# A change to a kernel

A Trainium2 kernel in raw Bass. Each change is traced through the code before it is run; then its result is given, and at the end why.

## The inputs

From the reference program:

~~~python
D_MODEL = 1024
BATCH = 1
SEQ = 1024
DEPTH = 1
DEC_BATCH = 1
DEC_SEQ = 512
PAST_LEN = 128
HEAD_DIM = 64
DIFF_HEADS = 4
DIFF_QK_DIM = HEAD_DIM
DIFF_V_DIM = 2 * HEAD_DIM
GQA_HEADS = 8
GQA_KV_HEADS = 2
GQA_GROUP = GQA_HEADS // GQA_KV_HEADS
DIFF_WIDTH = DIFF_HEADS * DIFF_V_DIM
GQA_WIDTH = GQA_HEADS * HEAD_DIM
MIX_WIDTH = DIFF_WIDTH + GQA_WIDTH
COL_SIZES = (DIFF_HEADS * 2 * DIFF_QK_DIM,
             DIFF_HEADS * 2 * DIFF_QK_DIM,
             DIFF_HEADS * DIFF_V_DIM,
             GQA_HEADS * HEAD_DIM,
             GQA_KV_HEADS * HEAD_DIM,
             GQA_KV_HEADS * HEAD_DIM)
IN_COLS = sum(COL_SIZES)
SPLITS = [int(v) for v in np.cumsum(COL_SIZES)[:-1]]
ROPE_THETA = 500000.0
PARTIAL_ROPE_DIM = HEAD_DIM // 4
AXIAL_THETA = 10000.0
GRID_W = 64
Q_BLOCK = 128
N_MEM = 256
XATTN_HEADS = 4
XATTN_HEAD_DIM = D_MODEL // XATTN_HEADS
D_FF = 2816
CONV_WIDTH = 3
EPS = 1e-6
kernel_name = "hybrid_diff_gqa2d_memxattn_convffn_encoder"
def setup_inputs(seed: int = 0) -> dict:
    key = jax.random.key(seed)
    ks = jax.random.split(key, 26)
    f32 = jnp.float32
    def nrm(k, shape, scale):
        return jax.random.normal(k, shape, f32) * scale
    def gain(k, shape):
        return 1.0 + 0.02 * jax.random.normal(k, shape, f32)
    L = DEPTH
    return {
        "x_prompt": nrm(ks[0], (BATCH, SEQ, D_MODEL), 1.0),
        "x_sample": nrm(ks[1], (DEC_BATCH, DEC_SEQ, D_MODEL), 1.0),
        "mem_prompt": nrm(ks[2], (BATCH, N_MEM, D_MODEL), 1.0),
        "mem_sample": nrm(ks[3], (DEC_BATCH, N_MEM, D_MODEL), 1.0),
        "norm_mix_g": gain(ks[4], (L, D_MODEL)),
        "w_in": nrm(ks[5], (L, D_MODEL, IN_COLS), D_MODEL ** -0.5),
        "lambda_q1": nrm(ks[6], (L, DIFF_QK_DIM), 0.1),
        "lambda_k1": nrm(ks[7], (L, DIFF_QK_DIM), 0.1),
        "lambda_q2": nrm(ks[8], (L, DIFF_QK_DIM), 0.1),
        "lambda_k2": nrm(ks[9], (L, DIFF_QK_DIM), 0.1),
        "diff_subln_g": gain(ks[10], (L, DIFF_V_DIM)),
        "gqa_q_norm_g": gain(ks[11], (L, HEAD_DIM)),
        "gqa_k_norm_g": gain(ks[12], (L, HEAD_DIM)),
        "w_out": nrm(ks[13], (L, MIX_WIDTH, D_MODEL), MIX_WIDTH ** -0.5),
        "norm_xattn_g": gain(ks[14], (L, D_MODEL)),
        "norm_mem_g": gain(ks[15], (L, D_MODEL)),
        "w_xq": nrm(ks[16], (L, D_MODEL, D_MODEL), D_MODEL ** -0.5),
        "w_xkv": nrm(ks[17], (L, D_MODEL, 2 * D_MODEL), D_MODEL ** -0.5),
        "w_xo": nrm(ks[18], (L, D_MODEL, D_MODEL), D_MODEL ** -0.5),
        "norm_ffn_g": gain(ks[19], (L, D_MODEL)),
        "w_up": nrm(ks[20], (L, D_MODEL, 2 * D_FF), D_MODEL ** -0.5),
        "conv_w": nrm(ks[21], (L, CONV_WIDTH, 2 * D_FF), 0.5),
        "conv_b": nrm(ks[22], (L, 2 * D_FF), 0.02),
        "w_down": nrm(ks[23], (L, D_FF, D_MODEL), D_FF ** -0.5),
        "final_norm_g": gain(ks[24], (D_MODEL,)),
    }
def setup_inputs(seed=0):
    import zlib
    import numpy as np
    out = dict(_drawn_inputs(seed))
    spreads = {}
    factors = {'norm_mix_g': 2.926,
     'lambda_q1': 3.896,
     'lambda_k2': 8.0,
     'diff_subln_g': 4.718,
     'gqa_q_norm_g': 8.0,
     'gqa_k_norm_g': 8.0,
     'norm_xattn_g': 8.0,
     'norm_mem_g': 8.0,
     'norm_ffn_g': 5.308,
     'conv_b': 4.883,
     'final_norm_g': 2.858}
    for name, (base, spread) in spreads.items():
        noise = np.random.default_rng([zlib.crc32(name.encode()), seed]).standard_normal(out[name].shape)
        drawn = base * np.exp(spread * noise) if base else spread * noise
        out[name] = __import__('jax').numpy.asarray(drawn.astype(out[name].dtype))
    for name, factor in factors.items():
        out[name] = (out[name] * factor).astype(out[name].dtype)
    return out
~~~

## The kernel

This version passes the check below. Parts that the changes do not touch are left out, as marked.

~~~python
import itertools
import math
from collections import deque, namedtuple
from contextlib import ExitStack
import numpy as np
import concourse.bass as bass
from concourse import mybir
F32 = mybir.dt.float32
F32R = mybir.dt.float32r
ALU = mybir.AluOpType
ACT = mybir.ActivationFunctionType
AX = mybir.AxisListType
P = 128
D = 1024
KT = D // P
# ... lines 16 to 19 left out
N_MEM = 256
MEM_TOK = 2 * N_MEM
MT = MEM_TOK // P
HD = 64
DIFF_HEADS = 4
GQA_HEADS = 8
GQA_GROUPS = 2
X_HEADS = 4
# ... lines 28 to 30 left out
BANK = 512
# ... lines 32 to 42 left out
def make_constants(nc, ctx, block):
    ident = ctx.enter_context(nc.sbuf_tensor("ident", [P, P], F32))
# ... lines 45 to 51 left out
        nc.gpsimd.affine_select(out=ident[:, :], in_=ident[:, :], compare_op=ALU.not_equal, fill=1.0,
                                base=0, pattern=[[-1, P]], channel_multiplier=1).then_inc(made, 1)
        pool.wait_ge(made, 3)
    return ident, half, made
UNITS = [("diff", n) for n in range(DIFF_HEADS)] + [("gqa", n) for n in range(GQA_GROUPS)]
NU = len(UNITS)
PT = SEQS[0] // P
HSLOTS, PSLOTS, COLS = 3, 6, 16
# ... lines 60 to 66 stand in the diff
    length = {"diff": (17.0, 8.6), "gqa": (7.4, 4.3)}
    pairs, now, score, turn, tile = [], 140.0, 0, 0, 0
    bounds = []
    for u, (kind, _) in enumerate(UNITS):
        diff = kind == "diff"
        begin = now
        for seg, (t0, S) in enumerate(SEGS):
            for head in range(1 if diff else 4):
                for q in range(0, S // P, 2):
                    step = length[kind][seg] * (0.87 if u == NU - 1 else 1.0)
                    pairs.append(Pair(len(pairs), u, diff, seg, head, t0 + q * P, t0, S, S // (2 * P), score, turn, tile, now, step))
                    score += 4 if diff else 2
# ... lines 79 to 82 left out
    return pairs, bounds
HOP = {"PE": 0.4, "DVE": 0.08, "ACT": 0.08, "POOL": 0.1}
OVERLAP = {"PE": 0.0, "DVE": 0.08, "ACT": 0.1, "POOL": 0.03}
RING = {"turn": "lo", "qk_turn": "qk_lo", "sumsq": "sub_mean", "spread": "finish", "total": "mean"}
PATIENCE = {"PE": 0.03, "DVE": 0.23, "ACT": 0.36, "POOL": 0.23, "SP": 0.0}
SHIFT = {
    "dl": {"coef": -20.2, "combine": 6, "eps_r": 29.7, "exp": 3.9, "finish": 8.6, "hi": 7.7, "inverse": -50.1, "lo": 9, "max":
          19.8, "mix": 5.2, "out": 11.2, "score": 1.3, "spread": -12.7, "store": 5.4, "sub_mean": 2, "sub_rstd": 11, "sumsq":
          -72.3, "turn": -0.5},
    "ds": {"coef": -18.7, "combine": -16.4, "eps_r": -16.7, "exp": -3.3, "finish": -31.2, "hi": -6.7, "inverse": 43.7, "lo": 8.4,
          "max": -15.7, "mix": 5.1, "out": 7.2, "score": -5.6, "spread": -0.8, "store": 0.8, "sub_mean": 21.1, "sub_rstd": -38.7,
          "sumsq": -22.8, "turn": 1.8},
    "gl": {"exp": -5.7, "hi": -3.5, "inverse": -0.7, "lo": -21.9, "max": -3.2, "merge": -28.7, "mix": 1, "out": -2.2, "scale": 0.3,
          "score": -1.7, "store": 28.5, "turn": 0.4},
    "gs": {"exp": -4.8, "hi": -4, "inverse": -1.6, "lo": -1.4, "max": -4.5, "merge": -0.6, "mix": -36.7, "out": -2.9, "scale":
# ... lines 98 to 105 left out
    if kind in ("proj", "nat", "qk_turn", "qk_hi", "qk_lo", "v_split", "rope", "head_mean", "head_rstd", "head_norm", "turn_round", "rope_add"):
# ... lines 107 to 112 left out
        self.after = {}
    def put(self, engine, due, takes, kind, what, *after):
        rank = due + self.shift.get(stage_of(kind, what), {}).get(kind, 0.0) if self.shift else due
        self.steps[engine].setdefault(kind, []).append((due, rank, takes, what))
        self.after[kind, what] = (engine, [o for o in after if o])
# ... lines 118 to 169 left out
def plan(pairs, bounds):
    steps = Plan(RING, PATIENCE, OVERLAP, HOP, SHIFT)
    put = steps.put
# ... lines 173 to 178 left out
        h, part = i // 4, i % 4
# ... lines 180 to 218 left out
    for i in range(NU * NT):
# ... lines 220 to 228 left out
        for s in range(4):
            slices = [("w_split", (u, 2 * s)), ("w_split", (u, 2 * s + 1))] if t == 0 else []
            if s:
                bank = ("proj", (i, s - 1))
            elif 0 < i <= NT:
                bank = ("nat", (i - 2,)) if i >= 2 else ("mem_row_out", ())
            else:
                bank = ("nat", (i - 1,)) if i else None
# ... lines 237 to 240 left out
        done = begin + 3 * gap + 1.1
# ... lines 242 to 253 left out
        else:
            first = i == DIFF_HEADS * NT
# ... lines 256 to 281 left out
    for p in pairs:
# ... lines 283 to 286 left out
        tiles = p.unit * NT + (PT if long else NT) - 1
# ... lines 288 to 293 left out
                put("PE", b, by_seg(0.46, 0.23), "score", (p, n, qt, 0), ("qk_lo", (tiles,)), olds[0], *early)
# ... lines 295 to 302 left out
                    put("PE", b, by_seg(0.91, 0.46), "score", (p, n, qt, 0), slot, ("qk_lo", (tiles,)))
# ... lines 304 to 320 left out
        first = max(ready + 0.2, free)
        free = first + space * p.chunks + 1.05
        whole = ("combine", (p, p.score + 3)) if p.diff else ("scale", (p, p.score + 1))
        merged = None if prev is None else ("out", (prev,)) if prev.diff else ("merge", (prev,))
        for c in range(p.chunks):
            b = first + space * c
            older = (p, c - 2) if c >= 2 else (prev, prev.chunks + c - 2) if prev else None
            put("PE", b, 0.46, "turn", (p, c), whole, ("turn", (p, c - 1)) if c else None)
            put("ACT", b + 0.6, 0.6, "hi", (p, c), ("turn", (p, c)), ("mix", older) if older else None)
            put("DVE", b + 1.25, 0.69, "lo", (p, c), ("hi", (p, c)))
            put("PE", b + space + 0.05, 0.72 if p.diff else 0.5, "mix", (p, c), ("lo", (p, c)), ("mix", (p, c - 1)) if c else merged,
                ("v_split", (tiles,)), ("nat", (NT - 1,)) if p.no == 0 else None)
        b = first + space * (p.chunks + 1) + 0.3
        if p.diff:
            put("POOL", ready, 0.6, "eps_r", (p,), ("exp", (p, p.score + 2, 0)), ("sub_mean", (pairs[p.no - 2],)) if p.no >= 2 else None)
            put("ACT", b, 0.85, "out", (p,), ("mix", (p, p.chunks - 1)), ("spread", (prev,)) if prev else None)
            put("PE", b + 1.0, 0.3, "sumsq", (p,), ("out", (p,)))
            put("DVE", b + 1.6, 0.15, "sub_mean", (p,), ("sumsq", (p,)), ("eps_r", (p,)))
            put("POOL", b + 2.0, 1.4, "sub_rstd", (p,), ("sub_mean", (p,)))
            put("PE", b + 3.6, 0.5, "spread", (p,), ("sub_rstd", (p,)))
            put("DVE", b + 4.4, 0.45, "finish", (p,), ("spread", (p,)))
            put("SP", b + 5.0, 0.13, "store", (p,), ("finish", (p,)))
        else:
            put("ACT", b, 0.38, "out", (p,), ("mix", (p, p.chunks - 1)), merged)
# ... lines 345 to 347 left out
    before = [p for p in pairs if p.unit == NU - 2][-1]
    for k in range(KT):
        put("SP", begin + 2 + 3 * k, 0.5, "out_load", (k,), ("proj", (NU * NT - 1, 3)),
            ("mix", (before, before.chunks - 1)))
        for part in range(2):
            put("POOL", begin + 12 + 11 * k + 5 * part, 1.8, "out_split", (k, part), ("out_load", (k,)))
    whole = [p for p in pairs if p.unit == NU - 1 and p.seg == 0][-1]
    for t in range(EARLY):
# ... lines 356 to 361 stand in the diff
    order = plan(pairs, bounds)
    ring, entries = {}, []
    for _, kind, what in order["PE"]:
        if kind in RING:
            key = (kind, what[0] if kind in ("qk_turn", "total") else what[0].no, what[1] if kind == "turn" else 0)
            ring[key] = len(entries)
            entries.append((kind, what))
    diff_pairs = [p.no for p in pairs if p.diff]
    n_diff = len(diff_pairs)
    last_unit = [p for p in pairs if p.unit == NU - 1]
    with ExitStack() as ctx:
# ... lines 373 to 393 left out
        mixed, sq = sb("mixed", [P, 2, 2 * P]), sb("sq", [P, 2 * P])
# ... lines 395 to 421 left out
        ps_s = ctx.enter_context(nc.psum_tensor("t_scores", [P, 2, 1024], F32))
        ps_t = ctx.enter_context(nc.psum_tensor("t_turn", [P, 2, BANK], F32))
# ... lines 424 to 436 left out
        value_stored, key_stored = [sem(f"value_stored{s}") for s in range(2)], [sem(f"key_stored{s}") for s in range(2)]
# ... lines 438 to 443 left out
        pool_step, roped, v_split = sem("pool_step"), sem("roped"), sem("v_split")
        qk_turned, qkhi_done, qklo_done = sem("qk_turned"), sem("qkhi_done"), sem("qklo_done")
        score_done, max_done, exp_done = sem("score_done"), sem("max_done"), sem("exp_done")
        inv_done, coef_done, combined, scaled = sem("inv_done"), sem("coef_done"), sem("combined"), sem("scaled")
        turned, pthi_done, ptlo_done, mix_done = sem("turned"), sem("pthi_done"), sem("ptlo_done"), sem("mix_done")
        copied, sq_done, sumsq_done, sub_mean_done = sem("copied"), sem("sq_done"), sem("sumsq_done"), sem("sub_mean_done")
        eps_done, sub_rstd_done, sub_diag_done = sem("eps_done"), sem("sub_rstd_done"), sem("sub_diag_done")
        spread_done, finished, merged = sem("spread_done"), sem("finished"), sem("merged")
        mixed_stored = [sem(f"mixed_stored{s}") for s in range(2)]
        out_loaded, out_split, tile_hi, tile_split, tile_loaded = [sem(f"out_loaded{k}") for k in range(2)], sem("out_split"), sem("tile_hi"), sem("tile_split"), [sem(f"tile_loaded{t}") for t in range(EARLY)]
# ... lines 454 to 477 left out
        def _(sp):
            sp.dma_start(gain_cols[:, :, :], a["gain_cols"]).then_inc(gains_loaded, 16)
            for _, kind, what in order["SP"]:
# ... lines 481 to 489 left out
                elif kind == "value_store":
                    h, o = what
                    sp.wait_ge(value_out, 4 * h + o + 1)
                    sp.dma_start(value_scratch[o * P:(o + 1) * P, h * X_HD:(h + 1) * X_HD],
                                 value_res[:, o % 2, :]).then_inc(value_stored[o % 2], 16)
# ... lines 495 to 499 left out
                elif kind == "x_load":
                    t, = what
                    if t >= 2:
                        sp.wait_ge(x_split, t - 1)
                        sp.wait_ge(squared, MT + t - 1)
# ... lines 505 to 516 left out
                elif kind == "axial_load":
                    sp.wait_ge(roped, DIFF_HEADS * NT)
                    for e in range(2):
                        sp.wait_ge(key_stored[e], 16 * X_HEADS)
# ... lines 521 to 527 left out
                elif kind == "store":
                    p, = what
                    unit = UNITS[p.unit][1]
                    if p.diff:
                        sp.wait_ge(finished, p.no + 1)
                        sp.dma_start(mix_scratch[unit * P:(unit + 1) * P, p.row:p.row + 2 * P],
                                     mixed[:, p.no % 2, :]).then_inc(mixed_stored[p.no % 2], 16)
                    else:
                        sp.wait_ge(merged, p.no - n_diff + 1)
                        top = DIFF_HEADS * P + (unit * 4 + p.head) * HD
                        sp.dma_start(mix_scratch[top:top + HD, p.row:p.row + 2 * P],
                                     mixed[0:HD, p.no % 2, :]).then_inc(mixed_stored[p.no % 2], 16)
# ... lines 540 to 555 left out
        def _(pool):
            nc.gpsimd.memset(ones[:, :], 1.0).then_inc(consts_made, 1)
            steps = 0
            for _, kind, what in order["POOL"]:
# ... lines 560 to 597 left out
                elif kind == "v_split":
# ... lines 599 to 613 left out
                    lo = v_lo[:, u % 2, t, :] if diff else v_hi[:, u % 2, t, HD:P]
# ... lines 615 to 621 left out
                elif kind == "rope":
# ... lines 623 to 626 left out
                    if UNITS[u][0] == "diff":
# ... lines 628 to 637 left out
                        nc.gpsimd.tensor_tensor(x, rot_a[:, 0:4, 0:16], rot_b[:, 0:4, 0:16], ALU.add).then_inc(roped, 1)
# ... lines 639 to 658 left out
                elif kind == "rope_add":
# ... lines 660 to 664 left out
                    nc.gpsimd.tensor_tensor(both, *(r[:, 4:5, :].to_broadcast([P, 2, HD]) for r in (rot_a, rot_b)),
                                            ALU.add).then_inc(roped, 1)
# ... lines 667 to 671 left out
                elif kind == "eps_r":
# ... lines 673 to 676 left out
                    pool.wait_ge(exp_done, n + 3)
# ... lines 678 to 691 left out
        def _(pe):
# ... lines 693 to 698 left out
            for _, kind, what in order["PE"]:
                if kind == "kv":
# ... lines 701 to 707 left out
                    for kk in range(4):
# ... lines 709 to 711 left out
                        for o in range(MT if part < 2 else 2):
# ... lines 713 to 720 left out
                            for j, (l, r) in enumerate(trio):
                                ins = nc.tensor.matmul(out, l, r, start=(k == 0 and j == 0 and (part >= 2 or o % 2 == 0)),
                                                       stop=(k == KT - 1 and j == 2 and (part >= 2 or o % 2 == 1)))
                    ins.then_inc(kv_done, 1)
# ... lines 725 to 731 left out
                elif kind == "mem_row":
                    pe.wait_ge(diag_made, MT)
                    nc.tensor.matmul(ps_o[:, :], ones[:, :], mem_diag[:, :], start=True, stop=True).then_inc(row_spread, 1)
                elif kind == "proj":
# ... lines 736 to 748 left out
                    for k in (2 * s, 2 * s + 1):
# ... lines 750 to 752 left out
                        for j, (l, r) in enumerate(((hh, w_hi), (hh, w_lo), (hl, w_hi))):
                            ins = nc.tensor.matmul(proj_bank(i), l, r[:, k, :], start=(k == 0 and j == 0),
                                                   stop=(k == KT - 1 and j == 2))
                    ins.then_inc(proj_done, 1)
                elif kind == "qk_turn":
                    i, = what
                    pe.wait_ge(roped, i + 1)
# ... lines 760 to 765 left out
                    for v, part in enumerate(parts):
                        ins = nc.tensor.transpose(ps_t[:, slot, v * P:(v + 1) * P], part, ident[:, :])
                    ins.then_inc(qk_turned, 1)
                elif kind == "score":
# ... lines 770 to 772 left out
                    if n == 0 and m == 0:
                        pe.wait_ge(key_out, 2 * X_HEADS)
                        pe.wait_ge(value_out, MT * X_HEADS)
                    elif n:
                        pe.wait_ge(exp_done, n + m - 1)
# ... lines 778 to 780 left out
                    bank = lambda z, c: ps_s[:, z % 2, c * BANK:(c + 1) * BANK]
                    if p.diff:
                        for c, keys in chunks:
                            nc.tensor.matmul(bank(n + m, c), x[:, m, tile], x[:, 2 + m, keys], start=True, stop=False)
                        for c, keys in chunks if m else []:
                            for z in range(2):
                                rows = slice(z * HD, (z + 1) * HD)
                                ins = nc.tensor.matmul(bank(n + z, c), x[rows, z, tile], x[rows, 4, keys], start=False, stop=True)
                                if c == chunks[-1][0]:
                                    ins.then_inc(score_done, 1)
                    else:
                        for c, keys in chunks:
                            nc.tensor.matmul(bank(n, c), x[:, p.head, tile], x[:, 4, keys], start=True, stop=False)
                            ins = nc.tensor.matmul(bank(n, c), x[:, p.head, tile], x[:, 5, keys], start=False, stop=True)
                        ins.then_inc(score_done, 1)
                elif kind == "turn":
# ... lines 797 to 802 left out
                    for kk in range(2):
                        for qt in range(2):
                            n = p.score + (2 * qt if p.diff else qt)
                            keys = slice((2 * c + kk) * P, (2 * c + kk + 1) * P)
                            ins = nc.tensor.transpose(ps_t[:, slot, kk * 2 * P + qt * P:kk * 2 * P + (qt + 1) * P],
                                                      prob[:, n % PSLOTS, keys], ident[:, :])
                    ins.then_inc(turned, 1)
                elif kind == "mix":
# ... lines 811 to 813 left out
                    if c == 0:
                        pe.wait_ge(v_split, p.unit * NT + (PT if p.seg == 0 else NT))
                        if p.no > n_diff:
                            pe.wait_ge(merged, p.no - n_diff)
                        elif p.no:
                            pe.wait_ge(copied, p.no)
                        else:
                            pe.wait_ge(nat_filled, NT)
                    for kk in range(2):
                        vt = p.t0 // P + 2 * c + kk
                        vh, vl = v_hi[:, p.unit % 2, vt, :], v_lo[:, p.unit % 2, vt, :]
                        ph, pl = (x[:, n % 2, kk * 2 * P:(kk + 1) * 2 * P] for x in (pt_hi, pt_lo))
                        trio = [(vh, ph), (vh, pl)] + ([(vl, ph)] if p.diff else [])
                        for j, (l, r) in enumerate(trio):
# ... lines 828 to 833 stand in the diff
                    slot = ring_slot("sumsq", p.no)
                    for qt in range(2):
                        ins = nc.tensor.matmul(ps_t[:, slot, qt:qt + 1], sq[:, qt * P:(qt + 1) * P], ones[:, 0:1],
                                               start=True, stop=True)
                    ins.then_inc(sumsq_done, 1)
                elif kind == "spread":
                    p, = what
                    pe.wait_ge(sub_diag_done, 2 * p.no + 2)
# ... lines 842 to 844 left out
        def _(act):
            for _, kind, what in order["ACT"]:
# ... lines 847 to 856 left out
                elif kind == "square":
# ... lines 858 to 860 left out
                    if j < MT:
# ... lines 862 to 880 left out
                elif kind == "value_out":
# ... lines 882 to 886 left out
                    if v >= 2:
                        act.wait_ge(value_stored[v % 2], 16 * (v // 2))
                    nc.scalar.activation(value_res[:, v % 2, :], value_bank(o), ACT.Copy, scale=rstd[:, o:o + 1]).then_inc(value_out, 1)
                elif kind == "nat":
                    i, = what
                    act.wait_ge(proj_done, 4 * i + 4)
                    if i < NT:
                        act.wait_ge(rstd_done, MT + i + 1)
# ... lines 895 to 904 left out
                elif kind == "qk_hi":
# ... lines 906 to 909 left out
                    if UNITS[i // NT][0] == "diff":
                        for m in range(2):
# ... lines 912 to 914 left out
                            ins = nc.scalar.copy(x[other, 2 + m, tile], ps_t[rows, slot, P:2 * P])
                        ins.then_inc(qkhi_done, 1)
# ... lines 917 to 921 left out
                elif kind == "exp":
# ... lines 923 to 926 left out
                    nc.scalar.activation(prob[:, n % PSLOTS, 0:p.keys], ps_s[:, n % 2, 0:p.keys], ACT.Exp,
                                         bias=max_neg[:, n % COLS:n % COLS + 1],
                                         accum_out=row_sum[:, n % COLS:n % COLS + 1]).then_inc(exp_done, 1)
                elif kind == "hi":
                    p, c = what
                    n, slot = p.turn + c, ring["turn", p.no, c] % 2
                    act.wait_ge(turned, n + 1)
# ... lines 934 to 936 left out
                elif kind == "out":
                    p, = what
                    act.wait_ge(mix_done, p.turn + p.chunks)
                    if p.diff:
                        if p.no >= 2:
                            act.wait_ge(*stored_before(p))
                        nc.scalar.copy(mixed[:, p.no % 2, :], ps_o[:, 0:2 * P]).then_inc(copied, 1)
# ... lines 944 to 946 left out
                        nc.scalar.activation(sq[:, :], mixed[:, p.no % 2, :], ACT.Square).then_inc(sq_done, 1)
                    else:
                        if p.no > n_diff:
                            act.wait_ge(merged, p.no - n_diff)
# ... lines 951 to 953 left out
                elif kind == "mix_hi":
# ... lines 955 to 957 left out
                    nc.scalar.copy(h_hi[0][:, :, cols], h_raw[0][:, :, cols]).then_inc(tile_hi, 1)
# ... lines 959 to 971 left out
        def _(dve):
            steps = 0
            for _, kind, what in order["DVE"]:
# ... lines 975 to 1015 left out
                elif kind == "head_mean":
                    i, = what
                    dve.wait_ge(nat_filled, i + 1)
                    if i > DIFF_HEADS * NT:
                        dve.wait_ge(roped, i)
                    else:
                        dve.wait_ge(roped, DIFF_HEADS * NT)
# ... lines 1023 to 1038 left out
                elif kind == "qk_lo":
# ... lines 1040 to 1043 left out
                    if UNITS[i // NT][0] == "diff":
                        for m in range(2):
# ... lines 1046 to 1048 left out
                            ins = nc.vector.tensor_tensor(x[rows, 4, tile], ps_t[rows, slot, P:2 * P], f32(x[rows, 2 + m, tile]),
                                                          ALU.subtract)
                        ins.then_inc(qklo_done, 1)
# ... lines 1052 to 1063 left out
                elif kind == "inverse":
                    p, n = what
                    dve.wait_ge(exp_done, n + 1)
# ... lines 1067 to 1096 left out
                elif kind == "merge":
# ... lines 1098 to 1100 left out
                    nc.vector.tensor_tensor(mixed[0:HD, p.no % 2, :], ps_o[0:HD, 0:2 * P], sq[0:HD, :], ALU.add).then_inc(merged, 1)
                elif kind == "mix_lo":
# ... lines 1103 to 1105 left out
                    nc.vector.tensor_tensor(h_lo[0][:, :, cols], h_raw[0][:, :, cols], f32(h_hi[0][:, :, cols]),
                                            ALU.subtract).then_inc(tile_split, 1)
                if kind == "fold" and what[0] == MT + 2:
# ... lines 1109 to 1117 left out
                    nc.vector.tensor_scalar(head_gain[:, 0, :], head_gain[:, 0, :], QK_SCALE, None, ALU.mult).then_inc(lam_step, 1)
                elif kind == "fold" and what[0] == MT + 5:
                    dve.wait_ge(lam_exp, 1)
                    nc.vector.tensor_tensor(lam[:, 1:2], lam[:, 3:4], lam[:, 2:3], ALU.subtract).then_inc(lam_step, 1)
                    dve.wait_ge(lam_step, 5)
                    nc.vector.tensor_scalar(lam[:, 0:1], lam[:, 1:2], -LAMBDA_INIT, None, ALU.add).then_inc(lam_step, 1)
                    dve.wait_ge(lam_step, 6)
        n_pairs, n_scores = len(pairs), pairs[-1].score + 2
        done = Done((roped, NU * NT), (turned, pairs[-1].turn + pairs[-1].chunks), (score_done, n_scores), (exp_done, n_scores),
                    (ptlo_done, pairs[-1].turn + pairs[-1].chunks), (mix_done, pairs[-1].turn + pairs[-1].chunks),
                    (merged, n_pairs - n_diff), [(m, 16 * (n_pairs // 2)) for m in mixed_stored],
                    [(v, 16 * MT * X_HEADS // 2) for v in value_stored], (out_split, 2 * KT), tile_split, [])
        done.kept.extend([z[0] for z in (*done[:7], *done.stored, *done.values, done.weights)] + [tile_split])
        return done
CH = TOK // BANK
TPC = BANK // P
EB = X_HD // P
XU = X_HEADS * CH
KB = 1024
FLOOR = 17056
H_AT = [64 * KB, 96 * KB, 128 * KB]
SAMPLE = range(SEQS[0] // P, NT)
XO_TILES = [0, 1, 2, 3, 8, 9, 10, 11, 4, 5, 6, 7]
LAST = FT - 1
# ... lines 1142 to 1147 left out
PRODUCT_BANK = {"w11": 2, "w12": 2, "s2": 3, "s3": 3, "s1": 0, "s4": 0, "w22": 1}
# ... lines 1149 to 1180 left out
def rest_plan():
    still = {e: 0.0 for e in ("PE", "DVE", "ACT", "POOL", "SP")}
    steps = Plan({}, still, still, {"PE": 0.4, "DVE": 0.1, "ACT": 0.1, "POOL": 0.12}, {})
    put = steps.put
# ... lines 1185 to 1191 left out
    for t in range(both):
# ... lines 1193 to 1210 left out
        for part in range(4):
# ... lines 1212 to 1223 left out
        done = b + 11.2
# ... lines 1225 to 1231 left out
        bank = ("h_hi" if raw(t - 2) else "h_lo", (t - 2,)) if t >= 2 else None
        if t == NT:
            bank = ("exp", (XU - 1, 1, 1))
        elif t == NT + 1:
            bank = ("pt_lo", (XU - 1,))
# ... lines 1237 to 1250 left out
        for part in range(4):
# ... lines 1252 to 1255 left out
        for part in range(2):
            put("POOL", b - (28 if h else 6) + 2 * part, 1.8, "k_split", (h, part), ("k_load", (h,)))
            put("POOL", b - (24 if h else 2) + 2 * part, 1.8, "v_split", (h, part), ("v_load", (h,)))
    for u in range(XU):
# ... lines 1260 to 1288 left out
        for e in range(EB):
            bank = ("o_out", (u - 1, e)) if u else ("y", (NT - 1,))
# ... lines 1291 to 1297 left out
        for part in range(2):
# ... lines 1299 to 1314 left out
def weight_slots(nc, tag, at, count, shape, step):
    hi = [nc.alloc_sbuf_tensor_at(f"{tag}_hi{k}", shape, F32R, offset=FLOOR + at + step * k) for k in range(count)]
    lo, raw = [[nc.alloc_sbuf_tensor_at(f"{tag}_{z}{k}", shape, d, offset=FLOOR + at + step * k + step // 2) for k in range(count)]
               for z, d in (("lo", F32R), ("raw", F32))]
    return hi, lo, raw
def rest_phase(nc, block, a, key_scratch, value_scratch, mix_scratch, o_scratch, x1, x2, sums, x_rows, y_rows, ident, half,
               wo_hi, wo_lo, h_hi, h_lo, h_raw, sems, done):
    order = rest_plan()
    both = 2 * NT
    with ExitStack() as ctx:
# ... lines 1325 to 1327 left out
        wxq_lo, wxq_raw = [[sb(f"wxq_{z}{s}", [P, KT, X_HD], at * KB, d) for s, at in enumerate((160, 8))] for z, d in (("lo", F32R), ("raw", F32))]
# ... lines 1329 to 1331 left out
        q_hi, q_lo = [[sb(f"q_{z}{s}", [P, EB, BANK], (48 + 8 * s + 4 * n) * KB, F32R) for s in range(2)] for n, z in enumerate(("hi", "lo"))]
        pt_hi, pt_lo = [[sb(f"pt_{z}{s}", [P, 2, BANK], (168 + 8 * s + 4 * n) * KB, F32R) for s in range(2)] for n, z in enumerate(("hi", "lo"))]
# ... lines 1334 to 1359 left out
        wop_lo, wop_raw = [{n: sb(f"{n}_{z}", [P, BANK], (at + 2) * KB, d) for n, at in W_OPERANDS.items()}
                           for z, d in (("lo", F32R), ("raw", F32))]
        wd_hi = [sb(f"wd_hi{c}", [P, BANK], at * KB, F32R) for c, at in enumerate(DOWN_SLOTS)]
        wd_lo, wd_raw = [[sb(f"wd_{z}{c}", [P, BANK], (at + 2) * KB, d) for c, at in enumerate(DOWN_SLOTS)] for z, d in (("lo", F32R), ("raw", F32))]
        we_hi = [sb(f"we_hi{c}", [P, BANK], at * KB, F32R) for c, at in enumerate((0, 4))]
        we_lo, we_raw = [[sb(f"we_{z}{c}", [P, BANK], (at + 2) * KB, d) for c, at in enumerate((0, 4))] for z, d in (("lo", F32R), ("raw", F32))]
# ... lines 1366 to 1368 left out
        g_raw = [sb(f"g_raw{c}", [P, 2 * BANK], at * KB) for c, at in enumerate((196, 200))]
# ... lines 1370 to 1378 left out
        x_p = sb("x_p", [P, PTILES, D], 32 * KB)
        gain_p, junk_p = sb("gain_p", [P, D], 96 * KB), sb("junk_p", [P, D], 100 * KB)
        small = 204 * KB
        def tiny(n, s):
            nonlocal small
            small += (4 * math.prod(s[1:]) + 31) // 32 * 32
            assert FLOOR + small <= 229376
            return sb(n, s, small - (4 * math.prod(s[1:]) + 31) // 32 * 32)
        stat, max_neg, row_sum, inv = tiny("stat", [P, 2, 2]), tiny("max_neg", [P, 4]), tiny("row_sum", [P, 4]), tiny("inv", [P, 4])
        taps, last_stat = tiny("taps", [P, 4, 2, FT]), tiny("last_stat", [P, NT, 2])
        bank = ctx.enter_context(nc.psum_tensor("r_bank", [P, 8 * BANK], F32))
        acc = lambda t: bank[:, t % 2 * D:(t % 2 + 1) * D]
        turn_bank = lambda t: bank[:, (4 + t % 2 * 2) * BANK:(6 + t % 2 * 2) * BANK]
        q_bank = lambda e: bank[:, e * BANK:(e + 1) * BANK]
        o_bank = lambda e: bank[:, (2 + e) * BANK:(3 + e) * BANK]
        score_bank = lambda g: bank[:, (4 + g) * BANK:(5 + g) * BANK]
        p_bank = bank[:, 6 * BANK:8 * BANK].rearrange("p (m c) -> p m c", m=2)
        one_bank = lambda b: bank[:, b * BANK:(b + 1) * BANK]
        down_bank = lambda n: one_bank(4 + n % 4)
        tap_of = lambda j, s, i: taps[:, j, s, i:i + 1]
        gain_loaded, taps_loaded = sem("gain_loaded"), sem("taps_loaded")
        x_loaded_mo, x_loaded_xo = [sem(f"x_loaded_mo{s}") for s in range(4)], [sem(f"x_loaded_xo{s}") for s in range(3)]
        y_stored_mo, y_stored_xo = [sem(f"y_stored_mo{s}") for s in range(4)], [sem(f"y_stored_xo{s}") for s in range(3)]
        m_loaded = [sem(f"m_loaded{s}") for s in range(4)]
        m_hi_done, m_split, acc_done, y_done = sem("m_hi_done"), sem("m_split"), sem("acc_done"), sem("y_done")
# ... lines 1404 to 1409 left out
        score_done, max_done, exp_done, inv_done, prob_done = sem("score_done"), sem("max_done"), sem("exp_done"), sem("inv_done"), sem("prob_done")
# ... lines 1411 to 1415 left out
        def _(pool):
            pool.wait_ge(*done.mixed)
            pool.wait_ge(*done.merged)
            pool.wait_ge(done.tiles, EARLY)
            for stored in done.stored:
                pool.wait_ge(*stored)
            nc.clear_and_free_semaphores([z for z in sems if z not in done.kept])
# ... lines 1423 to 1476 left out
        def _(sp):
            sp.wait_ge(*done.roped)
            sp.dma_start(gain[:, :], a["norm_xattn_g"][0].partition_broadcast(P)).then_inc(gain_loaded, 16)
            sp.dma_start(taps[:, :, :, :], a["taps"]).then_inc(taps_loaded, 16)
            for _, kind, what in order["SP"]:
                if kind == "x_load":
                    t, = what
                    slot, loaded, stored, turn = x_slot(t)
                    if t < NT:
                        if t >= 4:
                            sp.wait_ge(stored, 16 * (turn - 1))
                            sp.wait_ge(normed_done, t - 3)
                        elif t == 0:
                            sp.wait_ge(*done.turned)
                        elif t == 2:
                            sp.wait_ge(*done.mixed)
                        src = x_rows(t)
                    else:
                        j, tile = t - NT, XO_TILES[t - NT]
                        sp.wait_ge(y_stored_mo[tile % 4], 16 * (tile // 4 + 1))
                        if j >= 3:
                            sp.wait_ge(stored, 16 * (turn - 1))
# ... lines 1499 to 1503 left out
                elif kind == "m_load":
                    t, = what
                    if t >= NT:
                        j = t - NT
                        for e in range(EB):
                            sp.wait_ge(o_stored[XO_TILES[j] // TPC][e], 16 * X_HEADS)
                        if j >= 2:
                            sp.wait_ge(acc_done, 4 * (t - 1))
# ... lines 1512 to 1514 left out
                    if t == TPC:
                        sp.wait_ge(*done.scored)
                    elif t == 2 * TPC:
                        sp.wait_ge(*done.mixed)
                        sp.wait_ge(*done.turned)
                        for stored in done.stored:
                            sp.wait_ge(*stored)
# ... lines 1522 to 1526 left out
                elif kind == "y_store":
                    t, = what
                    slot, loaded, stored, turn = x_slot(t)
                    sp.wait_ge(y_done, t + 1)
                    tile = t if t < NT else XO_TILES[t - NT]
                    sp.dma_start((x1 if t < NT else x2)[tile * P:(tile + 1) * P, :], slot[:, :]).then_inc(stored, 16)
                elif kind == "wxq_load":
# ... lines 1534 to 1536 left out
                    elif h == 1:
                        sp.wait_ge(acc_done, 4 * NT)
                    else:
                        sp.wait_ge(*done.turned)
                    sp.dma_start(wxq_raw[h % 2][:, :, :], a["w_xq_heads"][h]).then_inc(wxq_loaded[h % 2], 16)
                elif kind == "k_load":
# ... lines 1543 to 1545 left out
                    else:
                        sp.wait_ge(acc_done, 4 * NT)
                    sp.dma_start(k_raw[h % 2][:, :, :],
                                 key_scratch[h * X_HD:(h + 1) * X_HD, :].rearrange("(e p) m -> p e m", p=P)).then_inc(k_loaded[h % 2], 16)
                elif kind == "v_load":
# ... lines 1551 to 1553 left out
                    else:
                        sp.wait_ge(acc_done, 4 * NT)
                        for stored in done.values:
                            sp.wait_ge(*stored)
# ... lines 1558 to 1571 left out
                elif kind == "block_load":
# ... lines 1573 to 1575 left out
                    if z < 2:
                        sp.wait_ge(*done.turned)
# ... lines 1578 to 1732 left out
        def _(pool):
            steps = 0
            for _, kind, what in order["POOL"]:
# ... lines 1736 to 1741 left out
                elif kind == "wxq_split":
                    h, part = what
                    if h == 0 and part == 0:
                        pool.wait_ge(*done.merged)
                        for stored in done.stored:
                            pool.wait_ge(*stored)
# ... lines 1748 to 1754 left out
                elif kind in ("k_split", "v_split"):
                    h, part = what
                    if kind == "k_split":
                        pool.wait_ge(k_loaded[h % 2], 16 * (h // 2 + 1))
                        hi, lo, raw = (z[h % 2][:, part, :] for z in (k_hi, k_lo, k_raw))
                    else:
                        pool.wait_ge(v_loaded[h % 2], 16 * (h // 2 + 1))
                        hi, lo, raw = (z[h % 2][:, 2 * part:2 * part + 2, :] for z in (v_hi, v_lo, v_raw))
# ... lines 1763 to 1765 left out
                    nc.gpsimd.tensor_tensor(lo, raw, f32(hi), ALU.subtract).then_inc(k_split if kind == "k_split" else v_split, 1)
# ... lines 1767 to 1786 left out
            def split_down(i, c):
# ... lines 1788 to 1791 left out
                hi, lo, raw = (z[2][:, c * BANK:(c + 1) * BANK] for z in (w_hi, w_lo, stage))
# ... lines 1793 to 1795 left out
                nc.gpsimd.tensor_tensor(lo, raw, f32(hi), ALU.subtract).then_inc(w_split[2], 1)
# ... lines 1797 to 1896 left out
        def _(pe):
            def sample_up(i, s, k):
# ... lines 1899 to 1904 left out
                for j, (l, r) in enumerate(((wh, hh), (wh, hl), (wl, hh))):
                    ins = nc.tensor.matmul(one_bank(s), l, r, start=(k == 0 and j == 0), stop=(k == KT - 1 and j == 2))
                if k == KT - 1:
                    ins.then_inc(up_done, 1)
            for _, kind, what in order["PE"]:
                if kind == "acc":
                    t, part = what
                    if part == 0:
                        if t < EARLY:
                            pe.wait_ge(done.tiles, t + 1)
                        else:
                            pe.wait_ge(m_split, t - EARLY + 1)
                        if t == 0:
                            pe.wait_ge(*done.weights)
                            pe.wait_ge(*done.exped)
                        if t == NT:
                            pe.wait_ge(q_split, EB * XU)
                        elif t == NT + 1:
                            pe.wait_ge(o_out_done, EB * XU)
# ... lines 1924 to 1929 stand in the diff
                        wh, wl = (wo_hi[k], wo_lo[k]) if t < NT else (wxo_hi[k], wxo_lo[k])
                        for c in range(D // BANK):
# ... lines 1932 to 1939 stand in the diff
                    if t == NT:
                        pe.wait_ge(exp_done, TPC * XU)
                    elif t == NT + 1:
                        pe.wait_ge(pt_split, XU)
                    elif t >= 2:
                        pe.wait_ge(*turn_read(t - 2))
                    else:
                        pe.wait_ge(*(done.merged if t else done.split_p))
                    for k in range(KT):
                        ins = nc.tensor.transpose(turn_bank(t)[:, k * P:(k + 1) * P], normed(t)[:, k * P:(k + 1) * P], ident[:, :])
                    ins.then_inc(norm_turned, 1)
                elif kind == "q":
# ... lines 1952 to 1962 left out
                    for k in range(4 * part, 4 * part + 4):
                        wh, wl = (w[h % 2][:, k, e * P:(e + 1) * P] for w in (wxq_hi, wxq_lo))
                        hh, hl = (x_[c][:, k, :] for x_ in (h_hi, h_lo))
                        for j, (l, r) in enumerate(((wh, hh), (wh, hl), (wl, hh))):
                            ins = nc.tensor.matmul(q_bank(e), l, r, start=(k == 0 and j == 0), stop=(k == KT - 1 and j == 2))
                    if part == 1:
                        ins.then_inc(q_done, 1)
                elif kind == "score":
# ... lines 1971 to 1977 left out
                    if u:
                        pe.wait_ge(exp_done, TPC * (u - 1) + 2 * g + 2)
                    m0 = 0 if c * BANK < SEQS[0] else N_MEM
                    for j in (2 * g, 2 * g + 1):
                        for e in range(EB):
                            qh, ql = (q[u % 2][:, e, j * P:(j + 1) * P] for q in (q_hi, q_lo))
                            kh, kl = (k[h % 2][:, e, m0:m0 + N_MEM] for k in (k_hi, k_lo))
                            for n, (l, r) in enumerate(((qh, kh), (qh, kl), (ql, kh))):
                                ins = nc.tensor.matmul(score_bank(g)[:, j % 2 * N_MEM:(j % 2 + 1) * N_MEM], l, r,
                                                       start=(e == 0 and n == 0), stop=(e == EB - 1 and n == 2))
                    ins.then_inc(score_done, 1)
                elif kind == "p_turn":
# ... lines 1990 to 1996 left out
                    for j, m in itertools.product((2 * g, 2 * g + 1), range(2)):
                        ins = nc.tensor.transpose(p_bank[:, m, j * P:(j + 1) * P], prob[:, j, m * P:(m + 1) * P], ident[:, :])
                    ins.then_inc(p_turned, 1)
                elif kind == "pv":
# ... lines 2001 to 2010 left out
                    for m in range(2):
                        vh, vl = (v[h % 2][:, m0 + m, e * P:(e + 1) * P] for v in (v_hi, v_lo))
                        ph, pl = (p[u % 2][:, m, :] for p in (pt_hi, pt_lo))
                        for j, (l, r) in enumerate(((vh, ph), (vh, pl), (vl, ph))):
                            ins = nc.tensor.matmul(o_bank(e), l, r, start=(m == 0 and j == 0), stop=(m == 1 and j == 2))
                    ins.then_inc(pv_done, 1)
# ... lines 2017 to 2024 left out
            def three(out, l_hi, l_lo, r_hi, r_lo, first, last, onto=False):
                for j, (l, r) in enumerate(((l_hi, r_hi), (l_hi, r_lo), (l_lo, r_hi))):
                    ins = nc.tensor.matmul(out, l, r, start=(first and j == 0), stop=(last and j == 2), skip_group_check=onto)
# ... lines 2028 to 2046 left out
            def product(i, name, k):
# ... lines 2048 to 2068 left out
                ins = three(one_bank(PRODUCT_BANK[name]), wop_hi[slot][:, mine], wop_lo[slot][:, mine],
                            hop_hi[PARTNER[name]][:, cols], hop_lo[PARTNER[name]][:, cols], opens and k == 0, k == HK - 1, not opens)
                if k == HK - 1:
                    ins.then_inc(op_done, 1)
# ... lines 2073 to 2096 left out
            def end_half(n, closing):
# ... lines 2098 to 2100 left out
                hi, lo, wh, wl = (e_hi, e_lo, we_hi, we_lo) if closing else (f_hi, f_lo, wd_hi, wd_lo)
# ... lines 2102 to 2128 left out
        def _(act):
# ... lines 2130 to 2244 left out
            first, second, whole = slice(0, BANK), slice(BANK, 2 * BANK), slice(0, 2 * BANK)
# ... lines 2246 to 2370 left out
        def _(dve):
            for _, kind, what in order["DVE"]:
                if kind == "m_lo":
                    t, = what
                    dve.wait_ge(m_hi_done, t - EARLY + 1)
                    hi, lo, raw = m_tiles(t)
# ... lines 2377 to 2683 left out
        wo_hi, wo_lo, wo_raw = weight_slots(nc, "wo", 0, KT, [P, D], 8 * KB)
        h_hi, h_lo, h_raw = [[nc.alloc_sbuf_tensor_at(f"h_{z}{c}", [P, KT, BANK], d, offset=FLOOR + H_AT[c] + 16 * KB * n)
                              for c in range(CH)] for z, d, n in (("hi", F32R, 0), ("lo", F32R, 1), ("raw", F32, 1))]
        sems = []
        done = trunk_phase(nc, block, made, sems, a, key_scratch, value_scratch, split_x, mix_scratch, ident, half, wo_hi, wo_lo, wo_raw,
                           h_hi, h_lo, h_raw)
# ... lines 2690 to 2711 left out
    cols = [[(DQ0 + u * P, P), (DK0 + u * P, P), (DV0 + u * P, P)] for u in range(DIFF_HEADS)]
# ... lines 2713 to 2743 left out
~~~

## The check

Each version is built for the chip and then run in the instruction-level simulator with its race detector on. The run must end, and the outputs must be finite and agree with the reference within bounds. A version can fail by a data race, a semaphore race, a deadlock, NaN or inf, wrong values, a read of memory that it has not written, or a refusal by the build. The simulator fills memory that was never written with NaN and refuses most reads of bytes that still belong to an earlier tile. The race detector takes semaphore waits and drains, with what follows from them, as order. Queue order serves between TensorE's matmuls and transposes, except in the row-tile case below; on another engine it does not order a compute instruction's write after an earlier compute instruction's read, whatever the distance. It also counts as data races, when nothing orders them, two engines on one PSUM bank and 32-partition quadrant, reads included; two matmuls from different row tiles of one tiling mode into one bank and quadrant; and two Pool instructions in which different Q7 cores both read or both write the same 16 partitions, the cores being counted from each operand's start partition. A wait on an engine's compute instruction covers its earlier compute instructions. Most reads of SBUF or PSUM bytes last written under another tensor's name are refused, padding included.

## Change 1, to the kernel above

~~~diff
--- before.py
+++ after.py
@@ -60,7 +60,7 @@
 NAT = 5 * P
 FOLDS = 4
 PARTS = 4 * X_HEADS
-EARLY = 2
+EARLY, FIRST_ACC = 2, 6
 Done = namedtuple("Done", "roped turned scored exped split_p mixed merged stored values weights tiles kept")
 Pair = namedtuple("Pair", "no unit diff seg head row t0 keys chunks score turn tile start length")
 def unit_pairs():
@@ -356,6 +356,11 @@
         put("SP", whole.start + 14 + t, 0.5, "mix_load", (t,), ("store", (whole,)))
         put("ACT", pairs[-2].start + 4 * t, 1.06, "mix_hi", (t,), ("mix_load", (t,)))
         put("DVE", pairs[-2].start + 4 * t + 1.2, 1.23, "mix_lo", (t,), ("mix_hi", (t,)))
+    last = pairs[-1]
+    for k in range(FIRST_ACC):
+        for c in range(D // BANK):
+            put("PE", last.start + 100 + 2 * k + c, 0.66, "first_acc", (k, c), ("mix_lo", (0,)), ("exp", (last, last.score, 0)),
+                ("out_split", (KT - 1, 1)))
     return steps.placed()
 def trunk_phase(nc, block, made, sems, a, key_scratch, value_scratch, split_x, mix_scratch, ident, half, wo_hi, wo_lo, wo_raw, h_hi, h_lo, h_raw):
     pairs, bounds = unit_pairs()
@@ -828,6 +833,16 @@
                             ins = nc.tensor.matmul(ps_o[:, 0:2 * P], l, r, start=(c == 0 and kk == 0 and j == 0),
                                                    stop=(c == p.chunks - 1 and kk == 1 and j == len(trio) - 1))
                     ins.then_inc(mix_done, 1)
+                elif kind == "first_acc":
+                    k, c = what
+                    if k == 0 and c == 0:
+                        pe.wait_ge(tile_split, 1)
+                        pe.wait_ge(out_split, 2 * KT)
+                        pe.wait_ge(exp_done, pairs[-1].score + 1)
+                    cols = slice(c * BANK, (c + 1) * BANK)
+                    hi, lo = h_hi[0][:, k, 0:P], h_lo[0][:, k, 0:P]
+                    for j, (l, r) in enumerate(((hi, wo_hi[k]), (hi, wo_lo[k]), (lo, wo_hi[k]))):
+                        nc.tensor.matmul(ps_s[:, 0, cols], l, r[:, cols], start=(k == 0 and j == 0), stop=(k == FIRST_ACC - 1 and j == 2))
                 elif kind == "sumsq":
                     p, = what
                     pe.wait_ge(sq_done, p.no + 1)
@@ -1924,6 +1939,9 @@
                         elif t >= 2:
                             pe.wait_ge(y_done, t - 1)
                     hi, lo, _ = m_tiles(t)
+                    onto = t == 0
+                    if onto and 2 * part < FIRST_ACC:
+                        continue
                     for k in (2 * part, 2 * part + 1):
                         if t == NT:
                             pe.wait_ge(wxo_split, 2 * k + 2)
@@ -1932,8 +1950,8 @@
                             cols = slice(c * BANK, (c + 1) * BANK)
                             for j, (l, r) in enumerate(((hi, wh), (hi, wl), (lo, wh))):
                                 ins = nc.tensor.matmul(acc(t)[:, cols], l[:, k, :], r[:, cols], start=(k == 0 and j == 0),
-                                                       stop=(k == KT - 1 and j == 2))
-                    ins.then_inc(acc_done, 1)
+                                                       stop=(k == KT - 1 and j == 2), skip_group_check=onto)
+                    ins.then_inc(acc_done, 1 + FIRST_ACC // 2 if onto else 1)
                 elif kind == "norm_turn":
                     t, = what
                     pe.wait_ge(normed_done, t + 1)
~~~

### Trace

**1. The hunks in order.**
- `EARLY, FIRST_ACC = 2, 6`: a new constant; `EARLY` keeps its value.
- Plan: 12 PE steps `first_acc (k, c)`, k 0..5 and c 0..1, after `mix_lo (0,)`, `exp (last, last.score, 0)` and `out_split (7, 1)`.
- Trunk PE branch: 36 matmuls into `ps_s[:, 0, cols]`, reading `h_hi[0]`, `h_lo[0]`, `wo_hi[k]`, `wo_lo[k]`, waiting on `tile_split`, `out_split`, `exp_done`.
- Rest PE branch: for t = 0, parts 0..2 hit `continue`.
- Rest matmul: `skip_group_check=onto`, and `then_inc(acc_done, 1 + FIRST_ACC // 2 if onto else 1)`.

**2. Are `ps_s[:, 0, :]` and `acc(0)` the same banks?** The accumulation begins under `t_scores` and ends under `r_bank`. `ps_s` is `[P, 2, 1024]` fp32, so 8 KiB per partition, four banks, and slot 0 is two of them. `acc(0)` is `bank[:, 0:1024]`, banks 0 and 1 of the eight-bank `r_bank`. The base of `ps_s` has to come from the neighbours. `turn_bank(0)` is banks 4 and 5, and `norm_turn` at t = 0 waits `done.split_p`, the count of readers of `ps_t`. `turn_bank(1)` is banks 6 and 7 and waits `done.merged`, the readers of `ps_o`. With `ps_s` declared just before `ps_t`, that places `ps_s` on banks 0..3, `ps_t` on 4..5 and `ps_o` above. Slot 0 is therefore banks 0 and 1, with c = 0 in bank 0 and c = 1 in bank 1 on both sides. The addresses agree.

**3. Is slot 0 free when `first_acc` starts?** The last pair is gqa, with scores `last.score` and `last.score + 1`. `score` grows by 4 or 2, so `last.score` is even and uses slot 0; the final score uses slot 1. `pe.wait_ge(exp_done, pairs[-1].score + 1)` requires the exp of number `last.score`, the last slot 0 reader on ACT. The DVE max supplies that exp's bias `max_neg`, so it has to precede it; its own lines are left out. The exp of the last score may still run on bank 2, which is another bank. The second bank of slot 0 was last read for a long segment, an earlier exp, and a wait on an engine's compute instruction covers its earlier compute instructions. No collision shows here.

**4. Could a later score overwrite slot 0?** The plan edge on `exp (last, last.score, 0)` puts `first_acc` after the slot 0 score of the last pair. The only score possibly after it is `last.score + 1`, whose `start=True` clears bits in its own 2 KiB bank, 2 of the eight. The other trunk PE work at the tail (`turn`, `mix`) writes `ps_t` and `ps_o`. Banks 0 and 1 keep both data and bits.

**5. Operands.** `tile_split >= 1` is raised by `mix_lo` of tile 0, itself after `tile_hi`, so both `h_hi[0]` and `h_lo[0]` hold tile 0. The `cols` expression is in a left-out line, but tile 0 of the four in a 512-column buffer is 0:128, matching `h_hi[0][:, k, 0:P]`. Tile 1's writes then go to 128:256, disjoint from the PE reads. `h_lo` and `h_raw` share an address; the last writer of tile 0's bytes is the `h_lo` subtract. `out_split >= 2 * KT` = 16 covers all eight weights, high and low; it is the same count as `done.weights`. The stationary operand is `[128, 128]` and the moving one `[128, 512]`, one bank of output: legal.

**6. Do the three waits block forever?** `tile_split` needs `mix_load (0,)`, which needs the store of the last long pair of the final unit, earlier PE work. `out_split` needs `out_load`, which needs the final projection and a mix of unit NU-2. None depends on PE steps that are planned after `first_acc`. The due time `last.start + 100` also lies well beyond the last pair, with step lengths near 4. The placement code and `stage_of` are partly left out, but integer tuples already pass through both as `out_split (k, part)` and `mix_hi (t,)`. The guard `k == 0 and c == 0` sits on the first appended step; per-kind lists are appended in that order. The exact `exp` key for a gqa pair is in left-out lines; the printed diff form is `(p, n, 0)`.

**7. Accumulation by hand.** k = 0, c = 0, j = 0: `start=True` clears bank 0's bits and writes 512 columns. j = 1 and 2 add. k = 0, c = 1, j = 0: the same for bank 1, a different bank, so bank 0's bits survive. k = 3 adds three products to each bank. k = 5, j = 2 has `stop=True`; by the PSUM page of the Trainium skill, `last_mm` changes nothing and bits stay set. In the rest phase part 3 runs k = 6 and 7: `start=(k == 0 and j == 0)` is False throughout, so each of the 12 matmuls adds where the bit is set. The total per column half is 8 × 3 = 24 products, none lost or doubled. `rest_plan` keeps parts 0..2 as empty steps.

**8. Are the t = 0 waits skipped by `continue`?** The `if part == 0` block precedes it, so `done.tiles`, `done.weights` and `done.exped` are still waited on at part 0. Part 3 follows in queue order.

**9. `acc_done`.** Before, four increments of 1 for tile 0. Now one of `1 + 6 // 2` = 4 on the last matmul of part 3. After t = 0 the value is 4, and after t = 1 it is 8, matching waits of the form `4 * (t - 1)` and `4 * NT`. It is not raised before the sum is complete. The skill overview says that compute semaphores increment by 1, so a step of 4 on a matmul is less usual; no printed line shows the builder refusing it. This remains a small open risk.

**10. Semaphore clearing.** The rest Pool block clears sems not in `done.kept`. `exp_done`, `out_split` and `tile_split` are all kept through `done[:7]`, `done.weights` and the explicit `[tile_split]`. The new waits race with no clear.

**11. The name change during accumulation.** The first `r_bank` matmul of k = 6 adds to bytes last written as `t_scores`. The check refuses most reads under another name. The matmul names the bank as output only; PSUM adds at the memory itself, and the PE has no PSUM read port. After k = 6 and 7 all 1024 columns are written as `r_bank`, so the read for y meets its own name. Whether the simulator counts the add as a read cannot be settled from printed lines. `skip_group_check=onto` covers the group check for t = 0, where the group was stopped under the other tensor.

**12. Order on PE and reuse.** The two halves are TensorE instructions with full 128-row operands, so queue order serves between them. Later overwriting of `h` tile 0 or `wo` is tied to `acc_done`, and reaching 4 implies that the earlier PE reads are complete.

**13. Weighing.** Banks, bits, counts and waits close. The riskiest access is the k = 6 accumulation onto `t_scores` bytes through `r_bank`, closed by the matching banks of step 2 and by `start` being False with `skip_group_check=onto`. The residual risks are a refusal by name (G) and a builder objection (H). The forecast is a pass.

Verdict before the run: it passes the check (chance of passing: 71 in 100).

### Result

The version read memory that it had not written, or went out of bounds.

~~~text
RuntimeError: Attempt to read data for psum tensor r_bank (id: 5) accessed memory that's potentially conflicting with
  - t_scores (line 427, 
~~~

## Trying a fix

Step 11 named it: the k = 6 add reads `r_bank` (id: 5) over bytes written as `t_scores` (line 427; the message is cut there). Tile 0's sum and its evacuation need one name, so `ps_s` slot 0 must reach `acc(0)`, which likely serves the y read too.

~~~diff
--- before.py
+++ after.py
@@ -62,5 +62,5 @@
 PARTS = 4 * X_HEADS
 EARLY, FIRST_ACC = 2, 6
-Done = namedtuple("Done", "roped turned scored exped split_p mixed merged stored values weights tiles kept")
+Done = namedtuple("Done", "roped turned scored exped split_p mixed merged stored values weights tiles kept first")
 Pair = namedtuple("Pair", "no unit diff seg head row t0 keys chunks score turn tile start length")
 def unit_pairs():
@@ -1142,5 +1142,5 @@
                     (ptlo_done, pairs[-1].turn + pairs[-1].chunks), (mix_done, pairs[-1].turn + pairs[-1].chunks),
                     (merged, n_pairs - n_diff), [(m, 16 * (n_pairs // 2)) for m in mixed_stored],
-                    [(v, 16 * MT * X_HEADS // 2) for v in value_stored], (out_split, 2 * KT), tile_split, [])
+                    [(v, 16 * MT * X_HEADS // 2) for v in value_stored], (out_split, 2 * KT), tile_split, [], ps_s[:, 0, :])
         done.kept.extend([z[0] for z in (*done[:7], *done.stored, *done.values, done.weights)] + [tile_split])
         return done
@@ -1403,5 +1403,5 @@
         taps, last_stat = tiny("taps", [P, 4, 2, FT]), tiny("last_stat", [P, NT, 2])
         bank = ctx.enter_context(nc.psum_tensor("r_bank", [P, 8 * BANK], F32))
-        acc = lambda t: bank[:, t % 2 * D:(t % 2 + 1) * D]
+        acc = lambda t: bank[:, t % 2 * D:(t % 2 + 1) * D] if t else done.first
         turn_bank = lambda t: bank[:, (4 + t % 2 * 2) * BANK:(6 + t % 2 * 2) * BANK]
         q_bank = lambda e: bank[:, e * BANK:(e + 1) * BANK]
~~~

All 24 products per half of tile 0 now go to `t_scores`, and `acc(0)` carries that name to its readers; tile 2 starts afresh as `r_bank`. Addresses, banks, waits and counts stay as traced. The risks are a build that objects to a handle used after its `ExitStack` closed, and a left-out reader that reaches the bytes through `bank` or calls `acc(0)` for another purpose. Both seem less likely than a pass. Chance of passing: 72 in 100.

The patched version passed the check.

The run confirms that the check accepts the sum once `acc(0)` carries the name `t_scores`; the patched version was not run on a chip. The three edits form one path, and none was tested alone. They only quiet the check: if both views lie on banks 0 and 1, as step 2 infers, then addresses, waits and arithmetic are as before, and nothing of the change is given up. That the y read goes through `acc` was a guess at left-out lines.

## Why change 1 failed

The deciding rule stands in the check: most reads of bytes last written under another tensor's name are refused. A matmul without start adds to what the bank holds where the written-bit is set, and the checker evidently counts that add as a read. Before the change tile 0's first matmul in the rest phase was k = 0 with start True, an overwrite.

Only the checker is shown to object. The PSUM page of the Trainium skill says that the written-bits belong to physical PSUM and that tensors aliasing a bank share them. That both views lie on banks 0 and 1 is inferred; the version was not run on a chip.

The trace in hindsight. Step 11 found the access, quoted the rule and left open whether the simulator counts the add as a read. Its words "The matmul names the bank as output only; PSUM adds at the memory itself" describe the hardware port, whereas the rule concerns the checker, which needs the old value in order to add. The printed part of the message names no instruction, but it reports a read through `r_bank` that conflicts with `t_scores`, and the add is the access that fits; the patched run agrees.

Step 13 is the false step: it claimed closure "by the matching banks of step 2". Overlapping addresses are what make the name conflict possible, and `skip_group_check=onto` says nothing about names. Step 9 left the increment of 4 open; the patched version keeps that line and passes.

To carry over. When an accumulation is begun through one PSUM tensor and continued through another over the same banks, treat, for this check, the first matmul without start on those bytes as a read under the second name, and check that both halves use the same tensor.
